# A change to a kernel

A Trainium2 kernel in Tile for eight cores. Each change is traced through the code before it is run; then its result is given, and at the end why.

## The inputs

From the reference program:

~~~python
D_MODEL = 1024
BATCH = 1
SEQ = 1024
DEPTH = 4
CTX_LEN = 256
GRID_W = 64
N_MIXERS = 3
WIDTH = D_MODEL
POOL_WINDOWS = (2, 4, 8, 16)
N_POOL_GROUPS = 4
POOL_GROUP = WIDTH // N_POOL_GROUPS
HEAD_DIM = 64
N_HEADS = WIDTH // HEAD_DIM
WIN_ROWS_MAX = 8
WIN_COLS = 16
CONV_WIDTH = 3
EPS = 1e-6
N_POOL_LAYERS = (DEPTH + 2) // 3
N_NA_LAYERS = (DEPTH + 1) // 3
N_CONV_LAYERS = DEPTH // 3
kernel_name = "hybrid_pool_natten_shortconv_dit"
_drawn_inputs = setup_float32
def setup_float32(seed: int = 0) -> dict:
    key = jax.random.key(0)
    ks = jax.random.split(key, 20)
    nrm = jax.random.normal
    d, w = D_MODEL, WIDTH
    return {
        "x": nrm(ks[0], (BATCH, SEQ, d), jnp.float32),
        "c": nrm(ks[1], (BATCH, d), jnp.float32),
        "ctx": nrm(ks[2], (BATCH, CTX_LEN, d), jnp.float32),
        "c_ctx": nrm(ks[3], (d,), jnp.float32),
        "norm_g": 1.0 + 0.02 * nrm(ks[4], (DEPTH, d), jnp.float32),
        "ada_w": 0.5 * d ** -0.5 * nrm(ks[5], (DEPTH, d, 3 * d), jnp.float32),
        "ada_b": 0.01 * nrm(ks[6], (DEPTH, 3 * d), jnp.float32),
        "pool_w_in": d ** -0.5 * nrm(ks[7], (N_POOL_LAYERS, d, 2 * w), jnp.float32),
        "pool_w_grp": POOL_GROUP ** -0.5 * nrm(ks[8], (N_POOL_LAYERS, N_POOL_GROUPS, POOL_GROUP, POOL_GROUP), jnp.float32),
        "pool_scale": 1.0 + 0.1 * nrm(ks[9], (N_POOL_LAYERS, w), jnp.float32),
        "pool_w_out": w ** -0.5 * nrm(ks[10], (N_POOL_LAYERS, w, d), jnp.float32),
        "na_w_in": d ** -0.5 * nrm(ks[11], (N_NA_LAYERS, d, 4 * w), jnp.float32),
        "na_rpb": 0.1 * nrm(ks[12], (N_NA_LAYERS, N_HEADS, 2 * WIN_ROWS_MAX - 1, 2 * WIN_COLS - 1), jnp.float32),
        "na_w_out": w ** -0.5 * nrm(ks[13], (N_NA_LAYERS, w, d), jnp.float32),
        "conv_w_in": d ** -0.5 * nrm(ks[14], (N_CONV_LAYERS, d, 4 * w), jnp.float32),
        "conv_dw": CONV_WIDTH ** -0.5 * nrm(ks[15], (N_CONV_LAYERS, CONV_WIDTH, w), jnp.float32),
        "conv_db": 0.01 * nrm(ks[16], (N_CONV_LAYERS, w), jnp.float32),
        "conv_w_out": w ** -0.5 * nrm(ks[17], (N_CONV_LAYERS, w, d), jnp.float32),
        "final_g": 1.0 + 0.02 * nrm(ks[18], (d,), jnp.float32),
    }
def setup_float32(seed=0):
    import zlib
    import numpy as np
    out = dict(_drawn_inputs(seed))
    spreads = {}
    factors = {'ctx': 2.981,
     'norm_g': 4.291,
     'ada_b': 3.778,
     'na_rpb': 8.0,
     'conv_db': 64.0,
     'final_g': 8.147}
    for name, (base, spread) in spreads.items():
        noise = np.random.default_rng([zlib.crc32(name.encode()), seed]).standard_normal(out[name].shape)
        drawn = base * np.exp(spread * noise) if base else spread * noise
        out[name] = __import__('jax').numpy.asarray(drawn.astype(out[name].dtype))
    for name, factor in factors.items():
        out[name] = (out[name] * factor).astype(out[name].dtype)
    return out
def setup_inputs():
    return {k: jnp.asarray(v).astype(jnp.bfloat16) for k, v in setup_float32(0).items()}
~~~

## The kernel

This version passes the check below. Parts that the changes do not touch are left out, as marked.

~~~python
import numpy as np
import ml_dtypes
import concourse.bass as bass
from concourse import mybir
BF = mybir.dt.bfloat16
H = mybir.dt.float16
F32 = mybir.dt.float32
ALU = mybir.AluOpType
ACTF = mybir.ActivationFunctionType
AX = mybir.AxisListType
GROUP = [list(range(8))]
EPS = 1e-6
# ... lines 13 to 64 left out
def kernel(tc, ins, outs):
# ... lines 66 to 82 left out
    tab_d = nc.inline_tensor(_h(32.0 * tab.reshape(1024, 864)), name="tab_c")
    ident_d = nc.inline_tensor(_h(np.eye(128)), name="ident_c")
    rest = np.concatenate([_perm(), cmask.reshape(128, 128), bmask.reshape(128, 1536)], axis=1)
    rest_d = nc.inline_tensor(_h(rest), name="rest_c")
    zero_d = nc.inline_tensor(_bf(np.zeros((2, 512))), name="zero_c")
    sp_pid = nc.sync.partition_id()
    a_pid = nc.scalar.partition_id()
    s_next = (sp_pid + 1) % 8
    s_prev = (sp_pid + 7) % 8
    v_pid = nc.vector.partition_id()
    v_next = (v_pid + 1) % 8
    v_prev = (v_pid + 7) % 8
    with (
        tc.tile_pool(name="const", bufs=1) as cp,
        tc.tile_pool(name="wts", bufs=1) as wp,
        tc.tile_pool(name="acts", bufs=1) as ap_,
# ... lines 99 to 104 stand in the diff
        def wdma(dst, src, after=None):
            d = nc.sync.dma_start(out=dst, in_=src)
            sync = mybir.DependencyInfo(mybir.DependencyClass.Sync, mybir.DependencyReason.DATA)
            if len(recent) >= 5:
                tc.add_manual_dep(d.ins, recent[-5], sync, reason="bounded queue")
            if after is not None:
                tc.add_manual_dep(d.ins, after, sync, reason="behind the exchange")
            recent.append(d.ins.name)
        def load_ada(l):
            t = wp.tile([128, 8, 384], BF, name="ada", bufs=2)
            v = ins["ada_w"][l].rearrange("(k p) n -> p k n", p=128)
            for k in range(0, 8, 4):
                wdma(t[:, k:k + 4, :], v[:, k:k + 4, :])
            return t
        ones = cp.tile([128, 128], H, name="ones")
        dve.memset(ones[:], 1.0)
        wz = ap_.tile([128, 512], BF, name="wz", tag="gs")
# ... lines 122 to 143 stand in the diff
        mhalf = cp.tile([128, 1], F32, name="mhalf")
        pool.memset(mhalf[:], -0.5)
        def load_half(src, src0, after=None):
            t = wp.tile([128, 8, 1024], BF, name="w16", bufs=4)
            v = src.rearrange("(k p) n -> p k n", p=128)
            for s in range(0, 1024, 512):
                for k in range(0, 8, 2):
# ... lines 151 to 161 stand in the diff
            for g in range(0, 4, 2):
                wdma(t[:, g:g + 2].rearrange("p g k n -> p (g k) n"), ins["pool_w_grp"][j, g:g + 2].rearrange("g (k p) n -> p (g k) n", p=128))
            return t
        w0u = load_half(ins["pool_w_in"][0], 0)
        prm_b = sp.tile([48, 128], BF, name="prm_b", tag="cv")
        rdram = dp.tile([2, 512], BF, name="rdram")
        wdma(rdram[:, 0:16], zero_d[:, 0:16])
        wdma(rdram[:, 481:512], zero_d[:, 0:31])
        wdma(rdram[:, 16:481], ins["na_rpb"][0].rearrange("h r c -> h (r c)"))
        restt = ap_.tile([128, 1792], H, name="restt", tag="tG")
        wdma(restt[:], rest_d[:, :])
        w0g = load_half(ins["pool_w_in"][0], 1024)
        wdma(prm_b[0:16, :], ins["pool_scale"].rearrange("l (k q) -> (l k) q", q=128))
        wdma(prm_b[16:40, :], ins["conv_dw"][0].rearrange("t (k q) -> (t k) q", q=128))
        wdma(prm_b[40:48, :], ins["conv_db"][0].rearrange("(k q) -> k q", q=128))
        rd = rdram[:]
        mflat = ap_.tile([128, 392], BF, name="mflat", tag="recvk")
        for h in range(2):
            src = bass.AP(rd.tensor, rd.offset + h * 512, [[31, 4], [1, 16], [1, 392]])
            wdma(mflat[h * 64:(h + 1) * 64, :], src)
        ada1 = load_ada(1)
# ... lines 183 to 189 stand in the diff
        dve.tensor_copy(cpr[:], c_ps[:, 0:16])
        ctan = sp.tile([128, 16], F32, name="ctan")
        act.activation(ctan[:], cpr[:], ACTF.Tanh, scale=0.5)
        csl = sp.tile([128, 16], F32, name="csl")
        dve.scalar_tensor_tensor(csl[:], ctan[:], 1.0, cpr[:], op0=ALU.add, op1=ALU.mult)
        cst = cp.tile([128, 8, 2], H, name="cst")
        dve.tensor_scalar(cst[:].rearrange("p k w -> p w k"), csl[:].rearrange("p (w k) -> p w k", w=2), 0.5, None, op0=ALU.mult)
        prm = cp.tile([128, 92], F32, name="prm")
        hprm = cp.tile([128, 48], F32, name="hprm")
        def params(src, p0, p1):
# ... lines 200 to 209 stand in the diff
                for k in range(8):
                    pe.matmul(ps[:, 2 * t:2 * t + 2], wt[:, k, t * 128:(t + 1) * 128], cst[:, k, :], start=k == 0, stop=k == 7)
            dve.tensor_tensor(
                send[:, i * 6:(i + 1) * 6].rearrange("p (t w) -> p t w", w=2),
                ps[:, 0:6].rearrange("p (t w) -> p t w", w=2),
                prm[:, 32 + 3 * l:35 + 3 * l].unsqueeze(2).broadcast_to([128, 3, 2]),
                op=ALU.add,
            )
        def mod_share(layers, send):
            m = len(layers) * 6
            allm = sp.tile([128, 8, 18], F32, name="mall", tag=f"mall{layers[0]}", bufs=1)
            with tc.collective(replica_groups=GROUP, shared_outs=[allm[:, :, 0:m]], sems=1) as cc:
                inc = cc.remote_dma_broadcast_einops(allm[:, :, 0:m], send[:, 0:m], remote_sem=cc.sems[0], repeat="R p f -> S p R f")
                cc.wait_inc(cc.sems[0], inc, acquire=[allm[:, :, 0:m]])
            out_ = {}
            for i, l in enumerate(layers):
                md = cp.tile([128, 24, 2], F32, name=f"md{l}")
                dve.tensor_copy(md[:].rearrange("p (R t) w -> p R (t w)", t=3), allm[:, :, i * 6:(i + 1) * 6])
                out_[l] = {}
                for w in range(2 if l < 2 else 1):
                    a = cp.tile([128, 8], F32, name=f"a{l}{w}")
                    dve.scalar_tensor_tensor(a[:], md[:, 8:16, w], 1.0, prm[:, 8 * l:8 * l + 8], op0=ALU.add, op1=ALU.mult)
                    out_[l][w] = (a, md[:, 0:8, w], md[:, 16:24, w])
            return out_
        def gate_row(l, w, gcol):
            rows = 128 if w == 0 else 32
            dg = sp.tile([128, 8, 128], H, name="dg", bufs=1)
            pool.tensor_tensor(dg[:], ident[:].unsqueeze(1).broadcast_to([128, 8, 128]), gcol.unsqueeze(2).broadcast_to([128, 8, 128]), op=ALU.mult)
            gt = ap_.tile([rows, 1024], H, name=f"gate{l}{w}", tag=f"gate{l if w == 0 else 2}", bufs=1)
            gp = pp.tile([128, 1024], F32, name="s2")
            for hh in range(2):
                pe.matmul(gp[0:rows, hh * 512:(hh + 1) * 512], ones[:, 0:rows], dg[:, hh * 4:(hh + 1) * 4, :].rearrange("p a b -> p (a b)"), start=True, stop=True)
# ... lines 242 to 248 stand in the diff
            for i, (c0, c1) in enumerate(segs):
                act.activation(junk[0:rows, c0:c1], src[:, c0:c1], ACTF.Square, accum_out=ss[:, i:i + 1])
            if len(segs) == 1:
                dve.tensor_scalar(ss[:, 0:1], ss[:, 0:1], 1024 * EPS, None, op0=ALU.add)
# ... lines 253 to 258 stand in the diff
            sends = [(x[0:8, :], eb[0:8]), (x[120:128, :], eb[32:40])]
            hc = ap_.tile([104, 1024], H, name="hc")
            pool.memset(hc[:], 0.0)
            with tc.collective(replica_groups=GROUP, shared_outs=[v for _, v in sends], sems=len(sends)) as cc:
# ... lines 263 to 274 stand in the diff
                (ac, bc, _) = mods[1]
            tx = ap_.tile([128, 640], H, name="tx", tag="tx")
            tc_ = ap_.tile([32, 160], H, name="tcx", tag="sendq")
            th_ = ap_.tile([104, 64], H, name="thx", tag="thx")
            rx = rms(x, 128, "x", ((0, 1024),) if c is not None else SEGS)
            dve.tensor_scalar(tx[:], tabt[:, 0:640], rx[:], None, op0=ALU.mult)
            if c is not None:
                rc = rms(c, 32, "c")
                dve.tensor_scalar(tc_[:], tabt[0:32, 640:800], rc[:], None, op0=ALU.mult)
            hrow = 104 if c is not None else 40
            hD = ap_.tile([128, 8, 4, nt], H, name="hD", tag="big1")
            hI = ap_.tile([128, 8, nt], H, name="hI", tag="tA")
            mixed_in = ap_.tile([128, 8, nt], H, name="uD", tag="tB")
# ... lines 288 to 293 stand in the diff
                for k in range(8):
                    ks = slice(k * 128, (k + 1) * 128)
                    t = pp.tile([128, 512], F32, name="pt")
                    pe.matmul(t[:, 0:128], x[:, ks], tx[:, 512:640], start=True, stop=True, skip_group_check=True)
                    if k % 2 or c is not None:
                        dve.tensor_scalar(hI[:, k, 0:128], t[:, 0:128], ax[:, k:k + 1], bx[:, k:k + 1], op0=ALU.mult, op1=ALU.add)
                    else:
                        act.activation(hI[:, k, 0:128], t[:, 0:128], ACTF.Identity, bias=bx[:, k:k + 1], scale=ax[:, k:k + 1])
            def stage_d():
                for k in range(8):
                    ks = slice(k * 128, (k + 1) * 128)
                    t = pp.tile([128, 512], F32, name="s2")
                    xd = t[:, 0:512].rearrange("p (g t) -> p g t", g=4)
                    pe.matmul(t[:, 0:512], x[:, ks], tx[:, 0:512], start=True, stop=False, skip_group_check=True)
                    pe.matmul(ends(xd, 128), hc[0:40, ks], th_[0:40, :], start=False, stop=True, skip_group_check=True)
                    if c is None:
                        if k % 2:
                            dve.tensor_scalar(hD[:, k, :, 0:128], xd, ax[:, k:k + 1], None, op0=ALU.mult)
                        else:
                            act.activation(hD[:, k, :, 0:128], xd, ACTF.Identity, scale=ax[:, k:k + 1])
# ... lines 314 to 326 stand in the diff
                    ps = pp.tile([128, 512], F32, name="mm")
                    for e in range(2):
                        n = 2 * g + e
                        for k in range(8):
                            pe.matmul(ps[:, e * nt:(e + 1) * nt], wu[:, k, n * 128:(n + 1) * 128], hD[:, k, g, :], start=k == 0, stop=k == 7)
# ... lines 332 to 338 stand in the diff
                        n = 2 * g + e
                        for k in range(8):
                            pe.matmul(ps[:, e * nt:(e + 1) * nt], wgt[:, k, n * 128:(n + 1) * 128], hI[:, k, :], start=k == 0, stop=k == 7)
                    th = sp.tile([128, 2 * nt], F32, name="th")
                    act.activation(th[:], ps[:, 0:2 * nt], ACTF.Tanh, scale=0.5)
                    dve.scalar_tensor_tensor(gs[:, 2 * g:2 * g + 2, :].rearrange("p a t -> p (a t)"), th[:], 1.0, ps[:, 0:2 * nt], op0=ALU.add, op1=ALU.mult)
            def stage_m():
                for g in range(4):
                    ps2 = pp.tile([128, 512], F32, name="pt")
                    for e in range(2):
                        n = 2 * g + e
                        for cc_ in range(2):
                            pe.matmul(ps2[:, e * nt:(e + 1) * nt], wg[:, g, cc_, e * 128:(e + 1) * 128], mixed_in[:, 2 * g + cc_, :], start=cc_ == 0, stop=cc_ == 1)
                    for e in range(2):
                        n = 2 * g + e
# ... lines 354 to 360 stand in the diff
                halo_scale()
                stage_d()
# ... lines 363 to 368 stand in the diff
            parts = []
            for (a, b), tag in zip(SEGS, ("s2", "mm", "pt")):
                y = pp.tile([128, 512], F32, name="y", tag=tag)
                for n in range(8):
                    pe.matmul(y[0:rows, 0:b - a], at[:, n, c0:c0 + rows], wo[:, n, a:b], start=n == 0, stop=n == 7)
                parts.append(y)
            return parts
        def residual(y, gate, src, rows):
            xn_ = ap_.tile([rows, 1024], H, name=f"res{rows}", tag="resx" if rows == 128 else "tV", bufs=2 if rows == 128 else 1)
            for (a, b), ps in zip(SEGS, y):
                tmp = sp.tile([128, 512], H, name="rtmp")
# ... lines 380 to 390 stand in the diff
        Tall = ap_.tile([128, 4, 28, 32], BF, name="Tall")
        T0, T1, T3 = Tall[:, :, 0:8, :], Tall[:, :, 8:20, :], Tall[:, :, 20:28, :]
        gates0 = {}
        def after_u():
# ... lines 395 to 402 stand in the diff
            act.copy(mtab[:], mps[:, 0:392])
            cmaskt = restt[:, 128:256].rearrange("p (a b) -> p a b", a=4)
            bmaskt = restt[:, 256:1792].rearrange("p (a r b) -> p a r b", a=4, r=12)
            for cb in range(4):
                def mview(i0, n):
                    o = 8 + joff[cb] + i0 * 31
                    m = mtab[:]
                    return bass.AP(m.tensor, m.offset + o, [list(m.ap[0]), [31, n], [1, 32]])
                cm = cmaskt[:, cb, :].unsqueeze(1).broadcast_to([128, 8, 32])
# ... lines 412 to 435 stand in the diff
                ks = slice(k * 128, (k + 1) * 128)
                ps = pp.tile([128, 512], F32, name="pt" if k % 2 else "mm")
                pe.matmul(ps[:, 0:n], src[:, ks], e[:], start=True, stop=True)
                if k % 2:
                    dve.tensor_scalar(hT[:, k, c0:c0 + n], ps[:, 0:n], a[:, k:k + 1], b[:, k:k + 1], op0=ALU.mult, op1=ALU.add)
# ... lines 441 to 448 stand in the diff
                        pe.matmul(ps[:, e * nt:(e + 1) * nt], wt[:, k, (n + e) * 128:(n + e + 1) * 128], hT[:, k, 0:nt], start=k == 0, stop=k == 7)
                dst = send[:, n:n + 2, :].rearrange("p a t -> p (a t)")
                if (n // 2) % 2:
                    act.mul(dst, ps[:, 0:2 * nt], scale)
                else:
                    dve.tensor_scalar(dst, ps[:, 0:2 * nt], scale, None, op0=ALU.mult)
            inc = cc.remote_dma_broadcast_einops(recv[:], send[:], remote_sem=sem, rearrange="R p S f -> S p R f")
            cc.wait_inc(sem, inc, acquire=[recv[:]])
        vT = ap_.tile([128, 8, 160], H, name="recvv")
        kT = ap_.tile([128, 8, 160], H, name="recvk")
        qT = ap_.tile([128, 8, 128], H, name="recvq")
        sv_ = ap_.tile([128, 8, 160], H, name="sendv", tag="tA")
# ... lines 461 to 469 stand in the diff
        def gate_proj(n):
            ps = pp.tile([128, 512], F32, name="mm")
            for e in range(2):
                for k in range(8):
                    pe.matmul(ps[:, e * 128:(e + 1) * 128], wg[:, k, (n + e) * 128:(n + e + 1) * 128], hT[:, k, 0:128], start=k == 0, stop=k == 7)
            th = sp.tile([128, 256], F32, name="th4", tag="th")
            act.activation(th[:], ps[:, 0:256], ACTF.Tanh, scale=0.5)
            dve.scalar_tensor_tensor(gs[:, n:n + 2, 0:128], th[:].rearrange("p (a t) -> p a t", a=2), 1.0, ps[:, 0:256].rearrange("p (a t) -> p a t", a=2), op0=ALU.add, op1=ALU.mult)
# ... lines 478 to 480 left out
        starts = (0, 8, 24, 32)
        QB = ap_.tile([128, 16, 128], H, name="QB", tag="big1")
        pool.memset(QB[:], 0.0)
        qrows = qT[:].rearrange("p r (s c) -> p (r s) c", s=2)
        for rb in range(4):
            for h in range(2):
# ... lines 487 to 492 stand in the diff
            eng = dve if cb % 2 else pool
            eng.tensor_copy(
                vG[:, cb * 4:cb * 4 + 4, :].rearrange("p g (r c) -> p (g r) c", r=4).rearrange("p (a b) c -> p a b c", b=2),
                tok4(vT, 0, 16, starts[cb], 32),
            )
            ps = pp.tile([128, 512], F32, name="mm")
# ... lines 499 to 511 stand in the diff
            for cb in range(4):
                nr = 8 if rb in (0, 3) else 12
                tiles.append(dict(rb=rb, cb=cb, nr=nr, kr0=(0, 0, 4, 8)[rb], tab=(T0, T1, T1, T3)[rb], nl=nr // 4, lw=nr * 32, nch=nr // 4 + 2))
        def scores(d):
            rb, cb, lw = d["rb"], d["cb"], d["lw"]
            s = pp.tile([128, 1024], F32, name="s2")
            loc = s[:, 512 - lw:512]
            q = QB[:, rb * 4 + cb, :]
            pe.matmul(loc, ident[:], d["tab"][:, cb].rearrange("p r j -> p (r j)"), start=True, stop=False)
            pe.matmul(loc, q, tok4(kT, d["kr0"], d["nr"], starts[cb], 32), start=False, stop=True)
# ... lines 522 to 528 stand in the diff
        def normalise(d):
            rc_ = sp.tile([128, 1], F32, name="rc_", bufs=4)
            dve.reciprocal(rc_[:], d["sm"][:])
# ... lines 532 to 538 stand in the diff
            flat = pT[:].rearrange("p a t -> p (a t)")
            half = d["nch"] * 64
            dve.tensor_copy(flat[:, 0:half], pt[:, 0:half])
            act.copy(flat[:, half:2 * half], pt[:, half:2 * half])
            d["pT"] = pT
        def values(d):
            rb, cb, nch, nl = d["rb"], d["cb"], d["nch"], d["nl"]
            o = pp.tile([128, 512], F32, name="mm")
            for h in range(2):
                hs = slice(h * 64, (h + 1) * 64)
                for c in range(nch):
                    vt = V[:, cb * 4 + d["kr0"] // 4 + c, hs] if c < nl else V[:, 16 + c - nl, hs]
                    pe.matmul(o[hs, 0:64], vt, d["pT"][:, c, hs], start=c == 0, stop=c == nch - 1)
            d["o"] = o
        def gather(d):
            rb, cb = d["rb"], d["cb"]
# ... lines 555 to 577 stand in the diff
        wcv = load_half(cw, 2048)
        oA = ap_.tile([128, 8, 128], H, name="oA", tag="cb_")
        with tc.collective(replica_groups=GROUP, shared_outs=[oA[:]], sems=1) as cc:
            inc = cc.remote_dma_broadcast_einops(oA[:], oT[:].rearrange("p (s r) c -> p s (r c)", s=8), remote_sem=cc.sems[0], rearrange="R p S f -> S p R f")
            cc.wait_inc(cc.sems[0], inc, acquire=[oA[:]])
        at = ap_.tile([128, 8, 160], H, name="at")
        for n in range(0, 8, 4):
            dve.tensor_tensor(at[:, n:n + 4, 0:128], oA[:, n:n + 4, :], gs[:, n:n + 4, 0:128], op=ALU.mult)
        y = out_proj(at, wo1, 0, 128)
        x2 = residual(y, gate1, x1, 128)
        warm(8, x2[:, 0:512])
        ex = scaled_eye(rms(x2, 128, "x", SEGS), 128, "x")
        hT = ap_.tile([128, 8, 130], H, name="hT2", tag="hT")
        (a, b, _) = mods[2][0]
        for k in range(8):
            ks = slice(k * 128, (k + 1) * 128)
            ps = pp.tile([128, 512], F32, name="pt" if k % 2 else "mm")
            pe.matmul(ps[:, 0:128], x2[:, ks], ex[:], start=True, stop=True)
            if k % 2:
                dve.tensor_scalar(hT[:, k, 1:129], ps[:, 0:128], a[:, k:k + 1], b[:, k:k + 1], op0=ALU.mult, op1=ALU.add)
            else:
                act.activation(hT[:, k, 1:129], ps[:, 0:128], ACTF.Identity, bias=b[:, k:k + 1], scale=a[:, k:k + 1])
        es = sp.tile([128, 2, 8], H, name="es", bufs=1)
        dve.tensor_copy(es[:, 0, :], hT[:, :, 1])
        dve.tensor_copy(es[:, 1, :], hT[:, :, 128])
        eb = ap_.tile([128, 10, 16], H, name="eb")
        pool.memset(eb[:, 0, :], 0.0)
        pool.memset(eb[:, 9, :], 0.0)
        with tc.collective(replica_groups=GROUP, shared_outs=[eb[:, 1:9, :]], sems=1) as cc:
            inc = cc.remote_dma_broadcast_einops(eb[:, 1:9, :], es[:].rearrange("p a k -> p (a k)"), remote_sem=cc.sems[0], repeat="R p f -> S p R f")
            cc.wait_inc(cc.sems[0], inc, acquire=[eb[:, 1:9, :]])
# ... lines 609 to 613 left out
        for n in range(0, 8, 2):
            ps = pp.tile([128, 512], F32, name="mm")
            for e in range(4):
                c0 = (n + e % 2) * 128
                wt = wcb if e >= 2 else wcg
                for k in range(8):
                    pe.matmul(ps[:, e * 128:(e + 1) * 128], wt[:, k, c0:c0 + 128], hT[:, k, 1:129], start=k == 0, stop=k == 7)
            th = sp.tile([128, 256], F32, name="th2", tag="th")
            act.activation(th[:], ps[:, 0:256], ACTF.Tanh, scale=0.5)
            g2 = sp.tile([128, 256], F32, name="g2")
            dve.scalar_tensor_tensor(g2[:], th[:], 1.0, ps[:, 0:256], op0=ALU.add, op1=ALU.mult)
            dve.tensor_tensor(bgs[:, n:n + 2, :].rearrange("p a t -> p (a t)"), g2[:], ps[:, 256:512], op=ALU.mult)
        at = ap_.tile([128, 8, 160], BF, name="at")
        for n in range(8):
            ps = pp.tile([128, 512], F32, name="pt" if n % 2 else "mm")
            for e in range(2):
                wt = wcv if e else wcc
                for k in range(8):
                    pe.matmul(ps[:, e * 130:(e + 1) * 130], wt[:, k, n * 128:(n + 1) * 128], hT[:, k, :], start=k == 0, stop=k == 7)
            cg = sp.tile([128, 130], F32, name="cg")
            act.copy(cg[:], ps[:, 0:130])
            cv = sp.tile([128, 130], F32, name="cv")
            dve.tensor_tensor(cv[:], cg[:], ps[:, 130:260], op=ALU.mult)
            t1 = sp.tile([128, 128], F32, name="t1")
            wcol = lambda t: hprm[:, 16 + t * 8 + n:16 + t * 8 + n + 1]
            act.activation(t1[:], cv[:, 1:129], ACTF.Identity, bias=hprm[:, 40 + n:41 + n], scale=wcol(1))
            dve.scalar_tensor_tensor(t1[:], cv[:, 0:128], wcol(0), t1[:], op0=ALU.mult, op1=ALU.add)
            dve.scalar_tensor_tensor(t1[:], cv[:, 2:130], wcol(2), t1[:], op0=ALU.mult, op1=ALU.add)
            pool.tensor_tensor(at[:, n, 0:128], t1[:], bgs[:, n, :], op=ALU.mult)
        y = out_proj(at, wo2, 0, 128)
        x3 = residual(y, gate2, x2, 128)
        warm(8, x3[:, 0:512])
        eb3 = wp.tile([128, 8, 1024], H, name="w16", bufs=4)
        w3g = load_half(ins["pool_w_in"][1], 1024)
        g3 = load_grp(1)
        w3u = load_half(ins["pool_w_in"][1], 0)
# ... lines 650 to 661 stand in the diff
        with tc.collective(replica_groups=GROUP, shared_outs=[every[:]], sems=1) as cc:
            inc = cc.remote_dma_broadcast_einops(every[:], fin[:], remote_sem=cc.sems[0], repeat="R p f -> S p R f")
            cc.wait_inc(cc.sems[0], inc, acquire=[every[:]])
        nc.sync.dma_start(out=out.rearrange("(r p) f -> p r f", p=128), in_=every[:])
~~~

## The check

Each version is built for the chip and then run in the instruction-level simulator with its race detector on. The run must end, and the outputs must be finite and agree with the reference within bounds. A version can fail by a data race, a semaphore race, a deadlock, NaN or inf, wrong values, a read of memory that it has not written, or a refusal by the build. The simulator fills memory that was never written with NaN and refuses most reads of bytes that still belong to an earlier tile. Tile gives a tile its slot at its first write; tiles of one tag take their slots in the order in which the code first writes them, while other ready work may be reordered; a deadlock over slots is found when the kernel is built.

## Change 1, to the kernel above

~~~diff
--- before.py
+++ after.py
@@ -99,6 +99,7 @@
         tc.tile_pool(name="small", bufs=2) as sp,
         tc.tile_pool(name="dscr", bufs=1, space=bass.MemoryType.DRAM) as dp,
         tc.psum_pool(name="ps", bufs=2) as pp,
+        tc.manual_schedule(engines={mybir.EngineType.PE, mybir.EngineType.Activation}),
     ):
         xin, cin = ins["x"][0], ins["ctx"][0]
         recent = []
@@ -122,22 +123,22 @@
         dve.memset(wz[:], 0.0)
         hc0 = ap_.tile([104, 1024], BF, name="hc0", tag="hc")
         dve.memset(hc0[:], 0.0)
+        ident = cp.tile([128, 128], H, name="ident")
+        nc.scalar.dma_start(out=ident[:], in_=ident_d[:, :])
         c_in = sp.tile([16, 128], BF, name="c_in", tag="t1")
         nc.scalar.dma_start(out=c_in[0:8, :], in_=ins["c"][0].rearrange("(k q) -> k q", q=128))
         nc.scalar.dma_start(out=c_in[8:16, :], in_=ins["c_ctx"].rearrange("(k q) -> k q", q=128))
         ada0 = load_ada(0)
-        ident = cp.tile([128, 128], H, name="ident")
-        nc.scalar.dma_start(out=ident[:], in_=ident_d[:, :])
         xb = ap_.tile([128, 1024], BF, name="xb")
         nc.sync.dma_start(out=xb[:], in_=xin[bass.ds(sp_pid * 128, 128), :])
+        tabt = cp.tile([128, 864], H, name="tabt")
+        nc.scalar.dma_start(out=tabt[:], in_=tab_d[bass.ds(a_pid * 128, 128), :])
+        cb_ = ap_.tile([32, 1024], BF, name="cb_")
+        nc.sync.dma_start(out=cb_[:], in_=cin[bass.ds(sp_pid * 32, 32), :])
         nc.sync.dma_start(out=hc0[0:8, :], in_=xin[bass.ds(s_next * 128, 8), :])
         nc.sync.dma_start(out=hc0[32:40, :], in_=xin[bass.ds(s_prev * 128 + 120, 8), :])
         nc.sync.dma_start(out=hc0[64:72, :], in_=cin[bass.ds(s_next * 32, 8), :])
         nc.sync.dma_start(out=hc0[96:104, :], in_=cin[bass.ds(s_prev * 32 + 24, 8), :])
-        cb_ = ap_.tile([32, 1024], BF, name="cb_")
-        nc.scalar.dma_start(out=cb_[:], in_=cin[bass.ds(a_pid * 32, 32), :])
-        tabt = cp.tile([128, 864], H, name="tabt")
-        nc.scalar.dma_start(out=tabt[:], in_=tab_d[bass.ds(a_pid * 128, 128), :])
         prm_a = sp.tile([44, 128], BF, name="prm_a", tag="cg")
         nc.gpsimd.dma_start(out=prm_a[0:32, :], in_=ins["norm_g"].rearrange("l (k q) -> (l k) q", q=128))
         nc.gpsimd.dma_start(out=prm_a[32:44, :], in_=ins["ada_b"].rearrange("l (t q) -> (l t) q", q=128))
@@ -151,11 +152,12 @@
                     wdma(t[:, k:k + 2, s:s + 512], v[:, k:k + 2, src0 + s:src0 + s + 512], after)
                     after = None
             return t
-        def load_wout(src):
+        def load_wout(src, after=None):
             t = wp.tile([128, 8, 1024], BF, name="wout", bufs=2)
             v = src.rearrange("(k p) n -> p k n", p=128)
             for k in range(8):
-                wdma(t[:, k:k + 1, :], v[:, k:k + 1, :])
+                wdma(t[:, k:k + 1, :], v[:, k:k + 1, :], after)
+                after = None
             return t
         def load_grp(j):
             t = wp.tile([128, 4, 2, 256], BF, name="wgrp", bufs=1)
@@ -183,7 +185,11 @@
         g0 = load_grp(0)
         wo0 = load_wout(ins["pool_w_out"][0])
         ada2 = load_ada(2)
-        wq = load_half(ins["na_w_in"][0], 0)
+        def warm(n, src):
+            ps = pp.tile([128, 512], F32, name="warm", tag="s2")
+            for _ in range(n):
+                pe.matmul(ps[:, 0:src.shape[1]], wz[:, 0:128], src[:], start=True, stop=True)
+        warm(6, wz)
         c_ps = pp.tile([128, 512], F32, name="mm")
         pe.matmul(c_ps[:, 0:16], c_in[:], ident[0:16, 0:16], start=True, stop=True)
         cpr = sp.tile([128, 16], F32, name="cpr")
@@ -200,10 +206,6 @@
             ps = pp.tile([128, 512], F32, name="pt")
             pe.matmul(ps[:, 0:p1 - p0], src[:], ident[0:p1 - p0, 0:p1 - p0], start=True, stop=True)
             dve.tensor_copy(prm[:, p0:p1], ps[:, 0:p1 - p0])
-        def warm(n, src):
-            ps = pp.tile([128, 512], F32, name="pt")
-            for _ in range(n):
-                pe.matmul(ps[:, 0:src.shape[1]], wz[:, 0:128] if src is wz else ident[0:src.shape[0], :], src[:], start=True, stop=True)
         def mod_part(l, wt, send, i):
             ps = pp.tile([128, 512], F32, name="pt")
             for t in range(3):
@@ -242,7 +244,7 @@
             act.copy(gt[:], gp[0:rows, :])
             return gt
         SEGS = ((0, 512), (512, 768), (768, 1024))
-        def rms(src, rows, name, segs=((0, 1024),)):
+        def rms(src, rows, name, segs=((0, 1024),), full=False):
             junk = sp.tile([128, 1024], BF, name="junk", bufs=1)
             ss = sp.tile([rows, 3], F32, name="ss" + name)
             r = sp.tile([rows, 1], F32, name="rs" + name)
@@ -253,6 +255,8 @@
             else:
                 dve.scalar_tensor_tensor(ss[:, 1:2], ss[:, 0:1], 1024 * EPS, ss[:, 1:2], op0=ALU.add, op1=ALU.add)
                 dve.tensor_tensor(ss[:, 0:1], ss[:, 1:2], ss[:, 2:3], op=ALU.add)
+            if full:
+                dve.tensor_scalar(ss[:, 0:1], ss[:, 0:1], 1.0 / 1024, None, op0=ALU.mult)
             pool.tensor_tensor(r[:], ss[:, 0:1], mhalf[0:rows, :], op=ALU.pow)
             return r
         def exchange_edges(x, eb):
@@ -263,12 +267,13 @@
                 for (src, v), sm in zip(sends, cc.sems):
                     inc = cc.remote_dma_broadcast_einops(v, src, remote_sem=sm, repeat="R p f -> S p R f")
                     cc.wait_inc(sm, inc, acquire=[v])
+            return hc
+        def take_edges(hc, eb):
             for off, slot in ((0, v_next), (32, v_prev)):
                 dve.tensor_copy(hc[off:off + 8, :], eb[off:off + 8, bass.ds(slot, 1), :].rearrange("p a f -> p (a f)"))
-            return hc
         def ends(v, n):
             return bass.AP(v.tensor, v.offset, [list(v.ap[0]), [n, 4], [n - 8, 2], [1, 8]])
-        def pool_layer(j, x, c, hc, mods, wu, wgt, wg, after_u=None):
+        def pool_layer(j, x, c, hc, mods, wu, wgt, wg, eb=None, after_u=None, after_g=None):
             nt = 160 if c is not None else 128
             (ax, bx, _) = mods[0]
             if c is not None:
@@ -288,6 +293,8 @@
             gs = ap_.tile([128, 8, nt], H, name="gs")
             at = ap_.tile([128, 8, nt], H if j == 0 else BF, name="at")
             def halo_scale():
+                if c is None:
+                    take_edges(hc, eb)
                 rh = rms(hc[0:hrow, :], hrow, "h")
                 dve.tensor_scalar(th_[0:hrow, :], tabt[0:hrow, 800:864], rh[:], None, op0=ALU.mult)
             def stage_i():
@@ -314,13 +321,12 @@
                         continue
                     act.activation(hD[:, k, :, 0:128], xd, ACTF.Identity, scale=ax[:, k:k + 1])
                     t = pp.tile([128, 512], F32, name="pt")
-                    cd = t[:, 160:288].rearrange("p (g t) -> p g t", g=4)
+                    cd = t[:, 128:256].rearrange("p (g t) -> p g t", g=4)
                     pe.matmul(t[:, 0:128], x[:, ks], tx[:, 512:640], start=True, stop=True, skip_group_check=True)
-                    pe.matmul(t[:, 128:160], c[:, ks], tc_[:, 128:160], start=True, stop=True, skip_group_check=True)
-                    pe.matmul(t[:, 160:288], c[:, ks], tc_[:, 0:128], start=True, stop=False, skip_group_check=True)
+                    pe.matmul(t[:, 128:288], c[:, ks], tc_[:, 0:160], start=True, stop=False, skip_group_check=True)
                     pe.matmul(ends(cd, 32), hc[64:104, ks], th_[64:104, :], start=False, stop=True, skip_group_check=True)
                     dve.tensor_scalar(hI[:, k, 0:128], t[:, 0:128], ax[:, k:k + 1], bx[:, k:k + 1], op0=ALU.mult, op1=ALU.add)
-                    dve.tensor_scalar(hI[:, k, 128:160], t[:, 128:160], ac[:, k:k + 1], bc[:, k:k + 1], op0=ALU.mult, op1=ALU.add)
+                    dve.tensor_scalar(hI[:, k, 128:160], t[:, 256:288], ac[:, k:k + 1], bc[:, k:k + 1], op0=ALU.mult, op1=ALU.add)
                     dve.tensor_scalar(hD[:, k, :, 128:160], cd, ac[:, k:k + 1], None, op0=ALU.mult)
             def stage_u():
                 for g in range(4):
@@ -332,7 +338,7 @@
                     dve.tensor_copy(mixed_in[:, 2 * g:2 * g + 2, :].rearrange("p a t -> p (a t)"), ps[:, 0:2 * nt])
             def stage_g(midway=None):
                 for g in range(4):
-                    if g == 2 and midway is not None:
+                    if g == 3 and midway is not None:
                         midway()
                     ps = pp.tile([128, 512], F32, name="mm")
                     for e in range(2):
@@ -354,7 +360,8 @@
                         dve.scalar_tensor_tensor(at[:, n, :], ps2[:, e * nt:(e + 1) * nt], hprm[:, 8 * j + n:8 * j + n + 1], gs[:, n, :], op0=ALU.mult, op1=ALU.mult)
             if c is None:
                 stage_i()
-                stage_g(halo_scale)
+                with tc.manual_schedule(engines={mybir.EngineType.DVE}):
+                    stage_g(halo_scale)
                 stage_d()
                 stage_u()
             else:
@@ -363,6 +370,7 @@
                 stage_u()
                 after_u()
                 stage_g()
+                after_g()
             stage_m()
             return at
         def out_proj(at, wo, c0, rows):
@@ -380,11 +388,11 @@
                 dve.tensor_tensor(tmp[0:rows, 0:b - a], ps[0:rows, 0:b - a], gate[:, a:b], op=ALU.mult)
                 dve.tensor_tensor(xn_[:, a:b], tmp[0:rows, 0:b - a], src[:, a:b], op=ALU.add)
             return xn_
-        warm(8, wz)
         params(prm_a, 0, 44)
+        warm(4, wz)
         send0 = sp.tile([128, 18], F32, name="msend", bufs=2)
         mod_part(0, ada0, send0, 0)
-        warm(9, xb[:, 0:512])
+        warm(5, xb[:, 0:512])
         mods0 = mod_share([0], send0)[0]
         sendm = sp.tile([128, 18], F32, name="msend", bufs=2)
         joff = (8, 0, 0, -8)
@@ -395,8 +403,6 @@
             params(prm_b, 44, 92)
             dve.tensor_scalar(hprm[:], prm[:, 44:92], 0.5, None, op0=ALU.mult)
             mod_part(1, ada1, sendm, 0)
-            gates0[0] = gate_row(0, 0, mods0[0][2])
-            gates0[1] = gate_row(0, 1, mods0[1][2])
             mps = pp.tile([128, 512], F32, name="pt")
             pe.matmul(mps[:, 0:392], restt[:, 0:128], mflat[:], start=True, stop=True)
             mtab = ap_.tile([128, 392], F32, name="mtab", tag="recvv")
@@ -412,24 +418,30 @@
                 pool.tensor_tensor(T0[:, cb], mview(4, 8), cm, op=ALU.add)
                 pool.tensor_tensor(T3[:, cb], mview(0, 8), cm, op=ALU.add)
                 pool.tensor_tensor(T1[:, cb], mview(0, 12), bmaskt[:, cb], op=ALU.add)
-        at = pool_layer(0, xb, cb_, hc0, mods0, w0u, w0g, g0, after_u)
-        mod_part(2, ada2, sendm, 1)
-        mod_part(3, load_ada(3), sendm, 2)
+        mods = {}
+        def after_g():
+            mod_part(2, ada2, sendm, 1)
+            gates0[0] = gate_row(0, 0, mods0[0][2])
+            gates0[1] = gate_row(0, 1, mods0[1][2])
+        at = pool_layer(0, xb, cb_, hc0, mods0, w0u, w0g, g0, None, after_u, after_g)
+        ada3 = load_ada(3)
+        mod_part(3, ada3, sendm, 2)
         mods = mod_share([1, 2, 3], sendm)
+        wq = load_half(ins["na_w_in"][0], 0)
         wv = load_half(ins["na_w_in"][0], 2048)
         wk = load_half(ins["na_w_in"][0], 1024)
         wg = load_half(ins["na_w_in"][0], 3072)
-        wo1 = load_wout(ins["na_w_out"][0])
         y = out_proj(at, wo0, 0, 128)
         x1 = residual(y, gates0[0], xb, 128)
         yc = out_proj(at, wo0, 128, 32)
-        c1 = residual(yc, gates0[1], cb_, 32)
+        warm(6, x1[:, 0:512])
         def scaled_eye(r, rows, name):
             t = ap_.tile([rows, rows], H, name="se" + name, tag="tx" if rows == 128 else "thx")
             dve.tensor_scalar(t[:], tabt[0:rows, 512:512 + rows], r[:], None, op0=ALU.mult)
             return t
         hT = ap_.tile([128, 8, 160], H, name="hT")
         ex = scaled_eye(rms(x1, 128, "x", SEGS), 128, "x")
+        c1 = residual(yc, gates0[1], cb_, 32)
         def hidden(w, src, e, c0, n):
             (a, b, _) = mods[1][w]
             for k in range(8):
@@ -441,8 +453,11 @@
                 else:
                     act.activation(hT[:, k, c0:c0 + n], ps[:, 0:n], ACTF.Identity, bias=b[:, k:k + 1], scale=a[:, k:k + 1])
         hidden(0, x1, ex, 0, 128)
-        def proj_send(wt, nt, scale, send, recv, cc, sem):
+        ec = scaled_eye(rms(c1, 32, "c"), 32, "c")
+        def proj_send(wt, nt, scale, send, recv, cc, sem, midway=None):
             for n in range(0, 8, 2):
+                if n == 4 and midway is not None:
+                    midway()
                 ps = pp.tile([128, 512], F32, name="mm")
                 for e in range(2):
                     for k in range(8):
@@ -461,9 +476,7 @@
         sk_ = ap_.tile([128, 8, 160], H, name="sendk", tag="tB")
         sq_ = ap_.tile([128, 8, 128], H, name="sendq")
         with tc.collective(replica_groups=GROUP, shared_outs=[vT[:], kT[:], qT[:]], sems=3) as cc:
-            proj_send(wq, 128, 0.125, sq_, qT, cc, cc.sems[2])
-            ec = scaled_eye(rms(c1, 32, "c"), 32, "c")
-            hidden(1, c1, ec, 128, 32)
+            proj_send(wq, 128, 0.125, sq_, qT, cc, cc.sems[2], lambda: hidden(1, c1, ec, 128, 32))
             proj_send(wv, 160, 1.0, sv_, vT, cc, cc.sems[0])
             proj_send(wk, 160, 1.0, sk_, kT, cc, cc.sems[1])
         gs = ap_.tile([128, 8, 160], H, name="gs")
@@ -487,6 +500,8 @@
                 src = qrows[h * 64:(h + 1) * 64, rb * 4:(rb + 1) * 4, :].rearrange("p r (b c) -> p b r c", b=4)
                 dst = QB[h * 64:(h + 1) * 64, rb * 4:(rb + 1) * 4, h * 64:(h + 1) * 64].rearrange("p b (r c) -> p b r c", r=4)
                 (pool if h else dve).tensor_copy(dst, src)
+        gate_proj(0)
+        gate_proj(2)
         V = ap_.tile([128, 18, 128], H, name="V", tag="tV")
         vG = ap_.tile([128, 18, 128], H, name="vG", tag="tG")
         for cb in range(4):
@@ -499,13 +514,11 @@
             for rg in range(4):
                 pe.matmul(ps[:, rg * 128:(rg + 1) * 128], vG[:, cb * 4 + rg, :], ident[:], start=True, stop=True)
             act.copy(V[:, cb * 4:cb * 4 + 4, :].rearrange("p a t -> p (a t)"), ps[:])
-        vcopy = pool.tensor_copy(vG[:, 16:18, :].rearrange("p a (r c) -> p (a r) c", c=32), vT[:, :, 128:160])
+        pool.tensor_copy(vG[:, 16:18, :].rearrange("p a (r c) -> p (a r) c", c=32), vT[:, :, 128:160])
         ps = pp.tile([128, 512], F32, name="mm")
         for e in range(2):
             pe.matmul(ps[:, e * 128:(e + 1) * 128], vG[:, 16 + e, :], ident[:], start=True, stop=True)
         act.copy(V[:, 16:18, :].rearrange("p a t -> p (a t)"), ps[:, 0:256])
-        gate_proj(0)
-        gate_proj(2)
         oT = ap_.tile([128, 16, 64], H, name="oT", tag="xb")
         tiles = []
         for rb in range(4):
@@ -522,7 +535,7 @@
             pe.matmul(s[:, 512:768], q, kT[:, :, 128:160], start=True, stop=True)
             sv = s[:, 512 - lw:768]
             nm = sp.tile([128, 1], F32, name="nm", bufs=3)
-            dve.tensor_reduce(nm[:], sv, axis=AX.X, op=ALU.max, negate=True)
+            d["red"] = dve.tensor_reduce(nm[:], sv, axis=AX.X, op=ALU.max, negate=True)
             d["p"] = sp.tile([128, 640], H, name="p", bufs=4)
             d["sm"] = sp.tile([128, 1], F32, name="sm", bufs=4)
             act.activation(d["p"][:, 0:lw + 256], sv, ACTF.Exp, bias=nm[:], accum_out=d["sm"][:])
@@ -532,7 +545,7 @@
             p = d["p"][:, 0:d["lw"] + 256]
             pool.tensor_scalar(p, p, rc_[:], 0.5, op0=ALU.mult, op1=ALU.mult)
         def turn(d):
-            pT = sp.tile([128, 5, 128], H, name="pT", bufs=2)
+            pT = sp.tile([128, 5, 128], H, name="pT", bufs=3)
             pt = pp.tile([128, 1024], H, name="pt")
             for c in range(d["nch"]):
                 pe.transpose(pt[:, c * 128:(c + 1) * 128], d["p"][:, c * 128:(c + 1) * 128], ident[:])
@@ -555,23 +568,24 @@
             dve.tensor_copy(oT[:, rb * 4:(rb + 1) * 4, cb * 16:(cb + 1) * 16], d["o"][:, 0:64].rearrange("p (r c) -> p r c", r=4))
         LAG = 3
         ET = mybir.EngineType
-        with tc.manual_schedule(engines={ET.PE, ET.Activation, ET.DVE, ET.Pool}):
-            for i in range(16 + LAG):
-                if i >= LAG:
+        with tc.manual_schedule(engines={ET.DVE, ET.Pool}):
+            for i in range(17 + LAG):
+                if LAG <= i < 16 + LAG:
                     turn(tiles[i - LAG])
                 if i < 16:
                     scores(tiles[i])
-                if i >= LAG:
-                    values(tiles[i - LAG])
+                if i > LAG:
+                    values(tiles[i - LAG - 1])
                 if 1 <= i <= 16:
                     normalise(tiles[i - 1])
-                if i >= LAG:
-                    gather(tiles[i - LAG])
-                if i in (7, 11):
-                    gate_proj(4 + 2 * (i == 11))
+                if i > LAG:
+                    gather(tiles[i - LAG - 1])
+                if i in (8, 17):
+                    gate_proj(4 + 2 * (i == 17))
         gate1 = gate_row(1, 0, mods[1][0][2])
         cw = ins["conv_w_in"][0]
-        wcg = load_half(cw, 3072, vcopy.ins.name)
+        wo1 = load_wout(ins["na_w_out"][0], tiles[0]["red"].ins.name)
+        wcg = load_half(cw, 3072)
         wcb = load_half(cw, 0)
         wo2 = load_wout(ins["conv_w_out"][0])
         wcc = load_half(cw, 1024)
@@ -650,12 +664,11 @@
         wo3 = load_wout(ins["pool_w_out"][1])
         fing = ap_.tile([128, 1024], BF, name="fing", tag="recvv")
         nc.sync.dma_start(out=fing[:], in_=ins["final_g"][:].partition_broadcast(128))
-        pool.tensor_scalar(fing[:], fing[:], 32.0, None, op0=ALU.mult)
         hc = exchange_edges(x3, eb3)
-        at = pool_layer(1, x3, None, hc, mods[3], w3u, w3g, g3)
+        at = pool_layer(1, x3, None, hc, mods[3], w3u, w3g, g3, eb3)
         y = out_proj(at, wo3, 0, 128)
         x4 = residual(y, gate3, x3, 128)
-        r = rms(x4, 128, "x", SEGS)
+        r = rms(x4, 128, "x", SEGS, True)
         fin = ap_.tile([128, 1024], BF, name="fin", tag="recvk")
         dve.scalar_tensor_tensor(fin[:], x4[:], r[:], fing[:], op0=ALU.mult, op1=ALU.mult)
         every = wp.tile([128, 8, 1024], BF, name="w16", bufs=4)
~~~

### Trace

1. Hunks in order.
 - A kernel-wide `tc.manual_schedule` for PE and Activation.
 - Loads of `ident`, `tabt` and `cb_` reordered; `cb_` moves to the sync queue.
 - `load_wout` gains `after`.
 - `wq` loads later. `warm` is rewritten: PSUM tag "s2", always `wz[:, 0:128]` as the stationary operand.
 - `rms` gains `full`.
 - `exchange_edges` is split, with `take_edges` reading `eb`.
 - Context columns of `t` merged into `128:288`.
 - `midway` moves to g == 3, with DVE in manual order; `after_g` is added.
 - Warm counts change; gate rows and `mod_part(2)` move.
 - New `warm(6, x1[:, 0:512])`; `c1` and `ec` move; `proj_send` gains `midway`.
 - `gate_proj(0)` and `gate_proj(2)` move earlier.
 - `pT` gets 3 buffers; the attention loop gains a trip.
 - `wo1` loads behind `tiles[0]["red"]`.
 - The factor of 32 leaves `fing`, and `full=True` is used at the end.

2. Early loads. `ident` is written by the scalar queue before the first PE read in `pe.matmul(c_ps[:, 0:16], c_in[:], ident...)`. `cb_` uses `sp_pid * 32`, a register of the queue that now issues it. The row range is unchanged, 32 rows per core, and the tile is still written before `rms(c, 32, "c")`.

3. PSUM. "s2" is [128,1024] fp32, 4 KiB or two banks, times 2 gives 4 banks. "mm" and "pt" are one bank each, times 2, giving 4. The total is 8 banks, which the Trainium skill's PSUM page gives as the whole. The warm tile, 512 fp32, fits in an "s2" slot, so no bank is added.

4. Context columns. `tc_` is [32,160]. Its columns 0:128 land at t 128:256 and its columns 128:160 at 256:288. `cd = t[:, 128:256]` and `t[:, 256:288]` read the same parts. Does the second start=True spoil the first result? The Trainium skill's PSUM page says the flag clears bits over the bank, not data; `t[:, 0:128]` is already complete and takes no more adds. `ends(cd, 32)` then accumulates on columns whose bits the 160-column matmul set. This agrees with the old arithmetic.

5. Final norm. The old value was 32·(S)^-0.5, with S the sum of squares plus 1024·EPS. The new one is (S/1024)^-0.5 = 32·S^-0.5. They are equal. With three segments the scaling follows the last add into `ss[:, 0:1]` and precedes the pow.

6. `take_edges`. `eb3` is acquired by `cc.wait_inc(sm, inc, acquire=[v])` for each send; the DVE copies come later in program order and read through tiles that Tile tracks. Slots are `v_next` and `v_prev`, as before. `hc` is zeroed by the memset in `exchange_edges` first. The copies precede `rms(hc...)` in `halo_scale`. No bytes are missing.

7. Attention loop. Trip 0: scores(0). Trip 3: turn(0), scores(3), normalise(2). Trip 4: turn(1), scores(4), values(0), normalise(3), gather(0). Trip 19: no turn, values(15), gather(15). Each tile is turned in trip i+3 and used in trip i+4. Live `pT` peaks at two against 3 buffers. `p` of tile i is written after tile i-3 is turned, so 4 buffers are enough. `gate_proj(4)` and `gate_proj(6)` run at trips 8 and 17, both inside range(20). All four pairs of gate columns are produced.

8. Weights. `ada` has 2 buffers: ada2 takes ada0's slot, whose `mod_part(0)` comes early on PE; ada3 takes ada1's slot, whose reader is in `after_u`. `w16` has 4: w0u, w0g, wq, wv, then wk and wg take the slots of w0u and w0g, read in stages u and g earlier. `wo1` waits for the first reduce, which does not need `wo1`. These edges point forward only.

9. `warm`. The old stationary operand was `wz[:, 0:128] if src is wz else ident[0:src.shape[0], :]`. The new one is `wz[:, 0:128]` always. Where does `wz` live? `wz = ap_.tile([128, 512], BF, name="wz", tag="gs")`, in a pool with `bufs=1`. In `pool_layer`, `gs = ap_.tile([128, 8, nt], H, name="gs")` takes the default tag "gs" in the same pool. One slot serves both, so the layer's first write into `gs`, in `stage_g`, needs `wz` released.

10. Who reads `wz` late? `warm(6, wz)`, `warm(4, wz)` and `warm(5, xb[:, 0:512])` all precede `pool_layer` and do no harm. `warm(6, x1[:, 0:512])` comes after it, and `warm(8, x2[:, 0:512])` and `warm(8, x3[:, 0:512])` later still. In the old code those last two read `ident`, so `wz` ended before the first `gs`.

11. Could the release come before the late reads? A tile's release depends on all of its accessors, so `wz` stays until the x3 warm matmuls finish. Follow the nearest one. The layer-0 `gs` write waits for the release of `wz`; that waits for the matmul with `x1` as moving operand; `x1` comes from `residual(y, gates0[0], xb, 128)`; `y` from `out_proj(at, wo0, 0, 128)`; `at` from `stage_m`, whose `dve.scalar_tensor_tensor(at[:, n, :], ... gs[:, n, :] ...)` reads `gs`. That is a cycle: `gs` needs `wz` gone, and the last readers of `wz` need `gs`.

12. Can any order open it? Manual order on PE keeps the warm matmuls after out_proj, and even free reordering cannot remove the data dependence on `x1`. A second slot does not exist: neither tile call passes its own `bufs`, and `ap_` has 1. No printed line rewrites `wz` under another tag. If the slot were handed over regardless, the late warm would read bytes belonging to `gs`, a stale read; but allocation happens at the first write against unreleased accessors, so the block comes first.

13. Weighing. The arithmetic, PSUM and loop changes close. The `wz`/`gs` cycle is certain on every schedule and is met at build, when slots are allocated. The forecast is a deadlock over the "gs" slot, with a stale-tile read as the remote alternative.

Verdict before the run: it deadlocks (chance of passing: 4 in 100).

### Result

The version deadlocked.

~~~text
concourse.bass_interp.DeadlockException: Deadlock detected!
Tile dg_619 (needed by I-620, InstTensorTensor from kernel.py::239) is waiting for a slot of tag 'dg' (without tag= or offset=, a tile's tag is its name) of pool 'small' (bufs=1); all of that tag's slots are held by dg_612.
Tile gs_291 (needed by I-525, InstTensorScalarPtr from kernel.py::350) is waiting for a slot of tag 'gs' (without tag= or offset=, a tile's tag is its name) of pool 'acts' (bufs=1); all of that tag's slots are held by wz_121.
Tile mm_546 (needed by I-547, InstMatmult from kernel.py::347) is waiting for a slot of tag 'mm' (without tag= or offset=, a tile's tag is its name) of pool 'ps' (bufs=2); all of that tag's slots are held by mm_506, mm_526.
Tile w16_729 (needed by I-730, InstDMACopy from kernel.py::107) is waiting for a slot of tag 'w16' (without tag= or offset=, a tile's tag is its name) of pool 'wts' (bufs=4); all of that tag's slots are held by w16_164, w16_702, w16_711, w16_720.
If the tiles on a line above must be live at the same time, raise bufs= for their tag or give some of them another tag.
Core 0, ins I-548, InstMatmult from kernel.py::347 deadlocked waiting for instruction I-547, InstMatmult from kernel.py::347 to start in instruction I-548
Core 0, ins I-549, InstMatmult from kernel.py::347 deadlocked waiting for instruction I-548, InstMatmult from kernel.py::347 to start in instruction I-549
Core 0, ins I-556, InstMatmult from kernel.py::347 deadlocked waiting for instruction I-554, InstMatmult from kernels/tile_own_b
~~~

## Trying a fix

Steps 9 to 12 found it: `gs_291`, needed by I-525, waits for `wz_121` in the single "gs" slot. The lines for `dg_619`, `mm_546` and `w16_729` are waits behind it. Data operands again need `ident` as stationary; a new tag would cost space.

~~~diff
--- before.py
+++ after.py
@@ -189,5 +189,5 @@
             ps = pp.tile([128, 512], F32, name="warm", tag="s2")
             for _ in range(n):
-                pe.matmul(ps[:, 0:src.shape[1]], wz[:, 0:128], src[:], start=True, stop=True)
+                pe.matmul(ps[:, 0:src.shape[1]], wz[:, 0:128] if src is wz else ident[0:src.shape[0], :], src[:], start=True, stop=True)
         warm(6, wz)
         c_ps = pp.tile([128, 512], F32, name="mm")
~~~

The last reader of `wz` becomes `warm(4, wz)`, ahead of the first `gs` write, so the slot is released without any layer result. `ident` is a constant already loaded for `params`, and no space is added; the "s2" tag of `warm` stays. The remaining risk is a second fault hidden behind the early stop, in the PE and Activation order or the rotation of `w16` and `wout`; the recount finds none. Chance of passing: 87 in 100.

The patched version passed the check.

The run confirms that the `gs` wait was the only fault the check finds; the patched version was not run on a chip. The patch cures the fault for the check and keeps `warm(6, x1[:, 0:512])`, "s2" and the moved loads. It gives up `wz` as the one stationary operand. "again need `ident`" is too strong: a tag of its own for `wz` would also end the shared slot, though no run tested that.

## Why change 1 failed

The deciding rule is Tile's: a tile's slot is released only after all of the tile's accessors, and in a one-slot tag the first write of the next tile waits for the release. That the tag has one slot comes from the code and the message. Before the change, the later calls of `warm` took `ident`, a constant under its own name, so every reader of `wz` came before `pool_layer`.

On a chip. The build stops while the instructions are being ordered, so no program exists and nothing reaches a chip.

The trace in hindsight. The forecast was right, and the cause is the one reported. Steps 9 to 11 decided it.

The passing patched version bears out the outcome of steps 2 to 8 for the simulator: loads, context columns, final norm, `take_edges`, the attention loop and the weight slots pass there together, though none was tested alone. The stale read that step 12 set aside did not occur.

To carry over. When a helper's operand changes to a tile that shares a one-slot tag, list every later call of the helper and check whether any must wait for work that needs the next tile of that tag, through its data, through a slot or through a fixed engine order.
